# A change to a kernel

A Trainium2 kernel in raw Bass. Each change is traced through the code before it is run; then its result is given, and at the end why.

## The inputs

From the reference program:

~~~python
D_MODEL = 1024
BATCH = 1
SEQ = 1024
DEPTH = 1
HEAD_DIM = 64
N_ATT_HEADS = 6
N_KV_GROUPS = 2
ATT_WIDTH = N_ATT_HEADS * HEAD_DIM
KV_WIDTH = N_KV_GROUPS * HEAD_DIM
N_IDX_HEADS = 8
IDX_DIM = 32
TOPK_MAX = 256
Q_BLOCK = 128
CONV_CHANNELS = 384
SHORT_CONV_K = 3
N_CROSS_HEADS = 4
CROSS_WIDTH = N_CROSS_HEADS * HEAD_DIM
MEM_LEN = 256
N_BRANCHES = 3
D_FF = 2816
FFN_CONV_K = 3
ROPE_THETA = 500000.0
ROPE_FRACTION = 4
NORM_EPS = 1e-6
PROJ_SIZES = (ATT_WIDTH, KV_WIDTH, KV_WIDTH, N_IDX_HEADS * IDX_DIM, IDX_DIM, N_IDX_HEADS,
              3 * CONV_CHANNELS, CROSS_WIDTH, N_BRANCHES * D_MODEL)
PROJ_WIDTH = sum(PROJ_SIZES)
N_MIXERS = 2
N_MEM = 256
MEM_HEADS = 4
MEM_HD = 64
SB_HEADS = 12
SB_HD = 64
SB_BLOCK = 128
HG_HEADS = 6
HG_DK = 128
HG_DV = 128
HG_CHUNK = 64
D_FF_2 = 4 * D_MODEL
D_MIX = SB_HEADS * SB_HD + MEM_HEADS * MEM_HD
SB_PROJ = 3 * SB_HEADS * SB_HD + MEM_HEADS * MEM_HD
N_LAYERS_A = (DEPTH + N_MIXERS - 1) // N_MIXERS
LN_EPS = 1e-5
def setup_inputs(seed=0):
    out = dict(first_inputs(seed))
    for name, value in second_inputs(seed + 1).items():
        if name != "x":
            out[name + "_2"] = value
    return out
def setup_inputs(seed=0):
    import zlib
    import numpy as np
    out = dict(_drawn_inputs(seed))
    spreads = {}
    factors = {'b_gate': 8.0, 'g_mem': 8.0, 'g_ffn': 4.074, 'g_final': 2.702, 'ln_ffn_b_2': 2.782}
    for name, (base, spread) in spreads.items():
        noise = np.random.default_rng([zlib.crc32(name.encode()), seed]).standard_normal(out[name].shape)
        drawn = base * np.exp(spread * noise) if base else spread * noise
        out[name] = __import__('jax').numpy.asarray(drawn.astype(out[name].dtype))
    for name, factor in factors.items():
        out[name] = (out[name] * factor).astype(out[name].dtype)
    return out
~~~

## The kernel

This version passes the check below. Parts that the changes do not touch are left out, as marked.

~~~python
from contextlib import ExitStack
import numpy as np
import concourse.bass as bass
from concourse import mybir
F32 = mybir.dt.float32
F32R = mybir.dt.float32r
ACT = mybir.ActivationFunctionType
ALU = mybir.AluOpType
AX = mybir.AxisListType
P = 128
S = 1024
D = 1024
KB = D // P
TB = S // P
MEM = 256
HD = 64
ATT_H, GROUPS = 6, 2
IDX_H, IDX_D = 8, 32
TOPK = 256
CONV = 384
FF, FF2 = 2816, 4096
SB_H = 12
FB, FB2 = FF // P, FF2 // P
FG = 4
EPS_RMS, EPS_LN = 1e-6, 1e-5
ALPHA = 2.0 ** 0.25
SCALE = HD ** -0.5
IDX_SCALE = (IDX_H * IDX_D) ** -0.5
NEG = -1e30
TAKEN = -3e38
BIG_E = 2.0 ** 60
RAW = 2
T_KI = 0
T_QI = 1
T_K = 3
T_Q = 4
T_V = 7
T_MEM = 8
T_CONV = 14
T_GATE = 23
T_ATT = T_GATE + 4 * KB
T_WO = T_ATT + KB // 2
T_FF = T_WO + KB
FULL, REST = FB // FG, FB % FG
FF_TILES = 2 * FG + KB // 2
T_KV2 = T_FF + FULL * FF_TILES
T_REST = T_KV2 + 4
T_MEM2 = T_REST + 2 * REST + KB // 2
T_SB = T_MEM2 + 2
# ... lines 50 to 53 left out
TILES = T_FF2 + FF2_GROUPS * FF2_TILES
FF_USES = 2 * FG + KB
U_KV2 = T_FF + FULL * FF_USES
U_REST = U_KV2 + 4
U_MEM2 = U_REST + 2 * REST + KB
U_SB = U_MEM2 + 2
# ... lines 60 to 68 left out
SMALL_N = _at
ROUNDS = TOPK // 8
IDX_STEPS = (TB - TOPK // P) * IDX_H
DSA_STEPS = TB * ATT_H
IDX_S = S - TOPK
STACK = 3 * IDX_D
MATRICES = ("ident", "ones", "swap_att", "swap_idx", "rep_ki", "rep_swap_ki", "causal_q", "strict_add", "neg_later",
            "neg_earlier")
def stick_plan():
    return [(hh, th, a, max(0, a * P - 512 * th)) for th in range(2) for a in range(4 * th + 3, -1, -1)
            for hh in range(2)]
PLAN = stick_plan()
NS = len(PLAN)
BODY = 2 * NS
CARRIES = np.cumsum([PLAN[n % NS][2] > 0 for n in range(BODY)]).tolist()
BETWEEN = {0: (0, 0, 2), 1: (0, 2, 4), **{n: (0, n + 2, n + 3) for n in range(2, 6)},
           9: (1, 0, 2), 10: (1, 2, 4), 11: (1, 4, 6), 12: (1, 6, 7), 13: (1, 7, 8),
           15: (2, 0, 2), **{n: (2, n - 14, n - 13) for n in range(16, 22)}}
SPLIT_STEPS = (1, 7, 15)
SUM_LAG, PV_LAG = 3, 5
COPY_V, TURN_V, SPLIT_V, COPY_K, COPY_Q = 6, 7, 8, 14, 22
def score_at(i):
    return P * (i * (i + 1) // 2)
def repeat(eng, n, body):
    body(0)
    with eng.Fori(1, n) as i:
        body(i)
def build(nc, io, out):
    with ExitStack() as ctx:
        base = (nc.sbuf_base + 31) // 32 * 32
        def at(name, shape, dtype, kib):
            return nc.alloc_sbuf_tensor_at(name, shape, dtype, offset=base + int(kib * 1024))
        def sem(name):
            return ctx.enter_context(nc.semaphore(name))
        def pair(name):
            return [sem(f"{name}{s}") for s in range(2)]
# ... lines 105 to 109 left out
        T = at("T", [P, 4, S], F32, 88)
# ... lines 111 to 116 left out
        Y0 = 112
# ... lines 118 to 120 left out
        score = at("score", [P, score_at(TB)], F32, Y0 + 20)
        rope_tab = at("rope_tab", [P, 4, S], F32, Y0 + 20)
        x_in = at("x_in", [P, KB, S], F32, Y0 + 38)
        qi_f = at("qi_f", [P, 2, S], F32, Y0 + 38)
        ki_f = at("ki_f", [P, S], F32, Y0 + 46)
        qc_f = at("qc_f", [P, 2, S], F32, Y0 + 98)
        m_hi = at("m_hi", [P, KB, MEM], F32R, Y0 + 74)
        m_lo = at("m_lo", [P, KB, MEM], F32R, Y0 + 82)
        ym_f = at("ym_f", [P, 2, S], F32, Y0 + 74)
        ym_hi = at("ym_hi", [P, 2, S], F32R, Y0 + 58)
        ym_lo = at("ym_lo", [P, 2, S], F32R, Y0 + 66)
        km_f = at("km_f", [P, 2, MEM], F32, Y0 + 90)
        vm_f = at("vm_f", [P, 2, MEM], F32, Y0 + 92)
        vm_t = at("vm_t", [P, 2, MEM], F32, Y0 + 94)
        m_in = at("m_in", [P, KB, MEM], F32, Y0 + 98)
# ... lines 136 to 152 left out
        y2_f = at("y2_f", [P, KB, S], F32, Y0 + 38)
# ... lines 154 to 159 left out
        out_low = at("out_low", [HD, 2, 512], F32, Y0 + 32)
# ... lines 161 to 164 left out
        def par(name, k=0):
            return small[:, SMALL[name] + k:SMALL[name] + k + 1]
# ... lines 167 to 173 left out
        dense = ctx.enter_context(nc.psum_tensor("dense", [P, 2, S], F32))
        side = ctx.enter_context(nc.psum_tensor("side", [P, 2, S], F32))
# ... lines 176 to 180 left out
        x_loaded = [sem(f"x_loaded{c}") for c in range(4)]
        mem_loaded, mem2_loaded = sem("mem_loaded"), sem("mem2_loaded")
        met = {e: sem(f"met_{e}") for e in ("pe", "act", "dve")}
        squares, squares_used = sem("squares_ready"), sem("squares_used")
        sum_ready, own_ready = sem("sum_ready"), sem("own_sums_ready")
        std_ready, diag_ready, spread_ready = sem("std_ready"), sem("diagonals_ready"), sem("spread_ready")
        scaled, shifted = sem("scaled_ready"), sem("shifted_ready")
# ... lines 188 to 213 left out
        pv_done, low_ready, y_copied = sem("stick_pv_done"), sem("stick_low_parts_ready"), sem("stick_heads_copied")
        x_spilled, x_returned = sem("x_spilled"), [sem(f"x_returned{n}") for n in range(2)]
        spill_gate = nc.dram_tensor("spill_gate", [KB, P, S], F32).ap()
        spill_x = nc.dram_tensor("spill_x", [P, KB, S], F32).ap()
        spill_part = nc.dram_tensor("spill_part", [KB, P, S], F32).ap()
        block = ctx.enter_context(nc.Block())
        def out_bank(hh, c0=0):
            return dense[:, 1, 512 * hh + c0:512 * hh + 512]
        def sum_bank(hh, c0=0):
            return side[:, 0, 512 * hh + c0:512 * hh + 512]
        def z_bank(n, c0=0):
            return side[:, 1, 512 * (n % 2) + c0:512 * (n % 2) + 512]
        def sp_strip(n):
            return sp_ring[:, n % 4, PLAN[n % NS][3]:512]
        def z_strip(n):
            return z_ring[:, n % 6, PLAN[n % NS][3]:512]
        def group_end(n):
            hh, th, a, _ = PLAN[n % NS]
            return 2 * (n // NS) + th if hh == 1 and a == 0 else None
        def emptied(eng, u, i=0, per=0):
            eng.wait_ge(sums_free[u % 2], i * (per // 2) + (u // 2 + 1))
        def meet(eng, me, count):
            count[0] += 1
            eng.drain().then_inc(met[me], 1)
            for other in met:
                if other != me:
                    eng.wait_ge(met[other], count[0])
        @block.sync
        def _(sp):
            sp.dma_start(m_in[:, :, :], io["mem_t"]).then_inc(mem_loaded, 16)
            sp.dma_start(small[:, :], io["small"]).then_inc(consts_in, 16)
            for name in MATRICES[:2]:
                sp.dma_start(mats[name][:, :], io[name]).then_inc(consts_in, 16)
            for r in range(RAW):
                sp.dma_start(raw[:, r, :], io["w_stream"][r]).then_inc(weights_loaded[r], 16)
            for name in MATRICES[2:]:
                sp.dma_start(mats[name][:, :], io[name]).then_inc(tables_in, 16)
            sp.dma_start(rope_tab[:, :, :], io["rope_tab"]).then_inc(tables_in, 16)
            sp.dma_start(stack_in[:, :], io["stack_mats"]).then_inc(tables_in, 16)
            with sp.Fori(1, TILES // RAW) as i:
                for r in range(RAW):
                    sp.wait_ge(weights_split, i * RAW + (r - RAW + 1))
                    sp.dma_start(raw[:, r, :], io["w_stream"][bass.ds(i * RAW + r, 1)].rearrange("a p k -> p (a k)")
                                 ).then_inc(weights_loaded[r], 16)
            for r in range(TILES % RAW):
                t = TILES // RAW * RAW + r
                sp.wait_ge(weights_split, t - RAW + 1)
                sp.dma_start(raw[:, r, :], io["w_stream"][t]).then_inc(weights_loaded[r], 16)
        CONSTS, TABLES = 16 * 3, 16 * len(MATRICES)
        @block.gpsimd
        def _(pool):
            def split(t, r, loads):
                pool.wait_ge(weights_loaded[r], loads)
                pool.tensor_tensor(w_hi[:, r % 2, :], raw[:, r, :], zero[:, 0:1].broadcast_to([P, D]), ALU.add).then_inc(weights_rounded, 1)
                pool.wait_ge(weights_rounded, t + 1)
                pool.tensor_tensor(w_lo[:, r % 2, :], raw[:, r, :], w_hi[:, r % 2, :].bitcast(F32), ALU.subtract
                                   ).then_inc(weights_split, 1)
            pool.memset(zero[:, :], 0.0)
            pool.drain()
            for r in range(RAW):
                if r >= 2:
                    pool.wait_ge(tile_done, r - 1)
                split(r, r, 16)
            def split_tiles(begin, end):
                def one(t):
                    pool.wait_ge(tile_done, t - 1)
                    split(t, t % RAW, 16 * (t // RAW) + 16)
                if begin % RAW:
                    one(begin)
                with pool.Fori(-(-begin // RAW), end // RAW) as i:
                    for r in range(RAW):
                        pool.wait_ge(tile_done, i * RAW + (r - 1))
                        split(i * RAW + r, r, i * 16 + 16)
                if end % RAW:
                    one(end - 1)
# ... lines 289 to 325 left out
        def _(pe):
            met_n, norm_n = [0], {"sq": 0, "mean": 0, "diag": 0}
            def halves(psum, s, width=S):
                return [psum[:, s, c:min(c + 512, width)] for c in range(0, width, 512)]
            def product(slot, outs, hi, lo, blocks, at_block=0, ready=None, begin=0, end=True):
                for b in range(begin, blocks):
                    w = slice(P * (at_block + b), P * (at_block + b) + P)
                    stop = end and b == blocks - 1
                    if ready is not None:
                        pe.wait_ge(ready, b + 1)
                    for c, o in enumerate(outs):
                        x = slice(c * 512, c * 512 + o.shape[-1])
# ... lines 338 to 342 left out
                return last
            def tile(t, u, hi=a_hi, lo=a_lo, blocks=KB, width=S, at_block=0, ready=None, i=0, per=(0, 0),
                     done=tile_done):
                s = u % 2
                if u >= 2:
                    pe.wait_ge(sums_free[s], i * (per[1] // 2) + u // 2)
                pe.wait_ge(weights_split, i * per[0] + (t + 1))
                product(t % 2, halves(dense, s, width), hi, lo, blocks, at_block, ready).then_inc(done, 1)
            def two_tiles(t, u, ready):
                for m in range(2):
                    if u + m >= 2:
                        pe.wait_ge(sums_free[(u + m) % 2], (u + m) // 2)
                pe.wait_ge(weights_split, t + 2)
                for b in range(KB):
                    pe.wait_ge(ready, b + 1)
                    for m in range(2):
                        last = product((t + m) % 2, halves(dense, (u + m) % 2), a_hi, a_lo, b + 1, begin=b, end=b == KB - 1)
                        if b == KB - 1:
                            last.then_inc(tile_done, 1)
            def sum_part(k, src, width, at=0):
                for c in range(0, width, 512):
                    e = min(width, c + 512)
                    last = pe.matmul(side[:, at, c:e], ones[:, :], src[:, c:e], start=k == 0, stop=k == KB - 1,
                                     skip_group_check=True)
                return last
            def squares_part(k, width=S):
                pe.wait_ge(squares, norm_n["sq"] + k + 1)
                sum_part(k, T[:, k % 2, 0:width], width).then_inc(squares_used if k < KB - 1 else sum_ready, 1)
            def rms(width, begin=0):
                for k in range(begin, KB):
                    squares_part(k, width)
                norm_n["sq"] += KB
                pe.wait_ge(diag_ready, norm_n["diag"] + 1)
                norm_n["diag"] += 1
                for c in range(0, width, 512):
                    e = min(width, c + 512)
                    last = pe.matmul(side[:, 1, c:e], ones[:, :], T[:, 2, c:e], start=True, stop=True)
                last.then_inc(spread_ready, 1)
            def residual_sum(k, u):
                emptied(pe, u + k)
                last = sum_part(k, x_res[:, k, :], S, at=1)
                if k == KB - 1:
                    last.then_inc(sum_ready, 1)
            pe.wait_ge(consts_in, CONSTS)
            rms(MEM)
            rms(S)
            def turn(n, src, matrices):
                for m, (v, matrix) in enumerate(matrices):
                    if m == 0:
                        emptied(pe, n)
                    if v >= 2:
                        pe.wait_ge(turn_free[v % 2], v // 2)
                    for c in range(0, S, 512):
                        last = pe.matmul(side[:, v % 2, c:c + 512], matrix[:, :], src[:, c:c + 512], start=True, stop=True)
                    last.then_inc(turned, 1)
            for t in range(T_KI, T_MEM):
                if t == 0:
                    two_tiles(t, t, parts["h"][1])
                    pe.wait_ge(tables_in, TABLES)
                elif t >= 2:
                    tile(t, t)
                if t == 1:
                    turn(0, T[:, 0, :], [(0, mats["rep_ki"]), (1, mats["rep_swap_ki"])])
                    pe.wait_ge(turn_free[0], 1)
                    for b in range(TB):
                        last = pe.matmul(side[:, 0, b * IDX_H:b * IDX_H + IDX_H], T[:, 0, b * P:b * P + P],
                                         small[:, SMALL["pick_wi"]:SMALL["pick_wi"] + IDX_H], start=True, stop=True,
                                         skip_group_check=True)
                    last.then_inc(turned, 1)
                elif t >= 2:
                    turn(t - 1, T[:, (t - 1) % 2, :], [(t + 1, mats["swap_idx" if t - 1 < T_K else "swap_att"])])
            emptied(pe, T_V)
            pe.wait_ge(turn_free[1], 4)
            for b in range(TB):
                last = pe.transpose(side[:, 1, b * P:b * P + P], T[:, T_V % 2, b * P:b * P + P], ident[:, :])
            last.then_inc(turned, 1)
# ... lines 419 to 433 left out
            def memory_block(t, b):
                if b == 0:
                    pe.wait_ge(sums_free[t % 2], t // 2)
                    pe.wait_ge(weights_split, t + 1)
                own = t < T_MEM + 4
                last = product(t % 2, halves(dense, t % 2, MEM if own else S), m_hi if own else a_hi, m_lo if own else a_lo,
                               b + 1, begin=b, end=b == KB - 1)
                if b == KB - 1:
                    last.then_inc(tile_done, 1)
            pe.wait_ge(parts["mem"][1], KB)
            for n in range(IDX_STEPS):
                i, h = TOPK // P + n // IDX_H, n % IDX_H
# ... lines 446 to 454 left out
            def probs_turn(n, n0, blocks):
                pe.wait_ge(lg_p, n0 + n + 1)
                if n >= 2:
                    pe.wait_ge(lg_oc, n0 + n - 1)
                for b in range(blocks):
                    last = pe.transpose(dense[:, n % 2, b * P:b * P + P], T[:, n % 2, b * P:b * P + P], ident[:, :])
                last.then_inc(lg_t, 1)
# ... lines 462 to 598 left out
            def turn_values(i, p, sums=dense[:, 0, :]):
                pe.wait_ge(v_copied, i * 2 + (p + 1))
                for b in range(TB):
                    last = pe.transpose(sums[:, b * P:b * P + P], sv_t[:, b * P:b * P + P], ident[:, :])
                last.then_inc(v_turned, 1)
            def stick_pairs(i, end=False):
                for n in range(BODY + PV_LAG):
                    if n < BODY:
# ... lines 607 to 609 left out
                        if n % NS == 0:
                            pe.wait_ge(qk_split, i * 4 + (2 * pr + 2))
                        if n >= 2:
                            pe.wait_ge(z_copied, i * BODY + (n - 1))
# ... lines 614 to 635 left out
                                  skip_group_check=True).then_inc(later_ready, 1)
                    if n >= PV_LAG:
                        m = n - PV_LAG
                        pr, (hh, th, a, c0) = m // NS, PLAN[m % NS]
                        first = a == 4 * th + 3
                        if first and m >= 2:
                            pe.wait_ge(y_copied, i * 8 + 2 * (2 * pr + th))
                        pe.wait_ge(w_split, i * BODY + (m + 1))
                        o = out_bank(hh, c0)
                        pe.matmul(o, sv[:, pr, a, hh, :], stick_hi[:, m % 2, c0:512], start=first, stop=False,
                                  skip_group_check=True)
                        pe.matmul(o, sv[:, pr, a, hh, :], stick_lo[:, m % 2, c0:512], start=False, stop=a == 0,
                                  skip_group_check=True).then_inc(pv_done, 1)
                    if n < BODY and not (end and n >= NS):
                        if n % NS in BETWEEN:
                            project(i, n // NS + 1, *BETWEEN[n % NS])
                        elif n % NS == TURN_V:
                            turn_values(i, n // NS + 1)
                pe.wait_ge(y_copied, i * 8 + 8)
            project(0, 0, 0, 0, KB)
            project(0, 0, 1, 0, KB, sums=dense[:, 1, :])
# ... lines 657 to 677 left out
                residual_sum(k, u_last)
            rms(S)
            meet(pe, "pe", met_n)
        @block.scalar
        def _(act):
            met_n, norm_n = [0], {"used": 0, "own": 0, "scaled": 0}
            def rms_squares(src, width, ready):
                for k in range(KB):
                    ready(k)
                    if k >= 2:
                        act.wait_ge(squares_used, norm_n["used"] + k - 1)
                    act.activation(T[:, k % 2, 0:width], src(k), ACT.Square).then_inc(squares, 1)
                norm_n["used"] += KB - 1
            def root(blocks, eps):
                norm_n["own"] += 1
                act.wait_ge(own_ready, norm_n["own"])
                act.activation(std[:, 0:blocks], own_sum[:, 0:blocks], ACT.Sqrt, bias=eps, scale=1.0 / D).then_inc(std_ready, 1)
            def round_scaled(dst, src, which, shift=None):
                for k in range(KB):
                    act.wait_ge(scaled, norm_n["scaled"] + k + 1)
                    if shift is not None:
                        act.activation(x_res[:, k, :], src(k), ACT.Identity, bias=par(shift, k)).then_inc(shifted, 1)
                        act.drain()
                        if dst is None:
                            act.dma_start(out[:, k, :], x_res[:, k, :]).then_inc(out_stored, 16)
                        else:
                            act.activation(dst[:, k, :], x_res[:, k, :], ACT.Copy).then_inc(parts[which][0], 1)
                    else:
                        act.activation(dst[:, k, :], src(k), ACT.Copy).then_inc(parts[which][0], 1)
                norm_n["scaled"] += KB
            for c in range(4):
                act.dma_start(x_in[:, 2 * c:2 * c + 2, :], io["x_t"][:, 2 * c:2 * c + 2, :]).then_inc(x_loaded[c], 16)
            act.wait_ge(consts_in, CONSTS)
            rms_squares(lambda k: m_in[:, k, :], MEM, lambda k: act.wait_ge(mem_loaded, 16))
            root(MEM // P, EPS_RMS)
            round_scaled(m_hi, lambda k: m_in[:, k, :], "mem")
            rms_squares(lambda k: x_in[:, k, :], S, lambda k: act.wait_ge(x_loaded[k // 2], 16))
            root(TB, EPS_RMS)
            round_scaled(a_hi, lambda k: x_in[:, k, :], "h")
            for t in range(T_KI, T_MEM):
                act.wait_ge(tile_done, t + 1)
                if t >= 2:
                    act.wait_ge(roped, t - 1)
                act.activation(T[:, t % 2, :], dense[:, t % 2, :], ACT.Copy).then_inc(sums_free[t % 2], 1)
            meet(act, "act", met_n)
            def memory_copy(t, u, n, qc):
                act.wait_ge(tile_done, t + 1)
                dst, width = (km_f[:, n, :], MEM) if n < 2 else (vm_t[:, n - 2, :], MEM) if n < 4 else (qc[:, n - 4, :], S)
                act.activation(dst, dense[:, u % 2, 0:width], ACT.Copy).then_inc(sums_free[u % 2], 1)
            act.activation(ki_hi[:, :], ki_f[:, :], ACT.Copy).then_inc(idx_round, 1)
            for t in range(2):
                act.activation(qi_hi[:, t, :], qi_f[:, t, TOPK:S], ACT.Copy).then_inc(idx_round, 1)
            for n in range(IDX_H + 1):
                act.wait_ge(stacked, n + 1)
                act.activation(ki_stack[0:STACK, :] if n == 0 else qi_stack[0:STACK, n - 1, :],
                               side[0:STACK, n % 2, 0:S if n == 0 else IDX_S], ACT.Copy).then_inc(stack_copied, 1)
            for n in range(IDX_STEPS):
                i = TOPK // P + n // IDX_H
# ... lines 736 to 765 left out
            def copy_turned(n, n0, width):
                act.wait_ge(lg_t, n0 + n + 1)
                if n >= 2:
                    act.wait_ge(lg_o, n0 + n - 1)
                act.activation(T[:, 2 + n % 2, 0:width], dense[:, n % 2, 0:width], ACT.Copy).then_inc(lg_tc, 1)
# ... lines 771 to 826 left out
            def fetch(j):
                act.dma_start(back[:, 2 * (j % 2), :], spill_gate[j]).then_inc(fetched[j % 2], 16)
                act.dma_start(back[:, 2 * (j % 2) + 1, :], spill_part[j]).then_inc(fetched[j % 2], 16)
# ... lines 830 to 844 left out
            def gated(i, t0, n_f, f0, per):
# ... lines 846 to 850 left out
                for f in range(n_f):
# ... lines 852 to 862 left out
                    act.wait_ge(product_ready, i * FG + (f0 + f + 1))
                    act.activation(b_hi[:, f, :], T[:, 2 * (f % 2), :], ACT.Copy).then_inc(parts["hidden"][0], 1)
            gu = [T_FF]
            repeat(act, FULL, lambda i: gated(i, T_FF, FG, 0, FF_TILES))
# ... lines 867 to 880 left out
            def take(i, p, c, sums=dense[:, 0, :]):
                act.wait_ge(tile_done, i * 6 + (T_SB + 3 * p + c + 1))
                if c == 0:
                    act.activation(sv_t[:, :], sums, ACT.Copy).then_inc(v_copied, 1)
                elif c == 1:
                    act.activation(sk_hi[:, p % 2, :], sums, ACT.Copy).then_inc(qk_rounded, 1)
                else:
                    act.activation(sq_hi[:, p % 2, :], sums, ACT.Copy, scale=SCALE).then_inc(qk_rounded, 1)
            def stick_pairs(i, end=False):
                for n in range(BODY + PV_LAG + 1):
                    e = n - PV_LAG - 1
                    if e >= 0 and group_end(e) is not None:
                        act.wait_ge(pv_done, i * BODY + (e + 1))
                        for hh in range(2):
                            last = act.activation(out_low[:, hh, :], out_bank(hh)[HD:P, :], ACT.Copy)
                        last.then_inc(low_ready, 1)
                    if n < BODY:
                        act.wait_ge(z_ready, i * BODY + (n + 1))
                        act.activation(sp_strip(n), z_bank(n, PLAN[n % NS][3]), ACT.Exp).then_inc(e_ready, 1)
                    if 1 <= n <= BODY:
                        m = n - 1
                        act.wait_ge(e_clip, i * BODY + (m + 1))
                        act.activation(sp_strip(m), sp_strip(m), ACT.Ln, bias=1.0).then_inc(ln_ready, 1)
                    if n < BODY:
                        if n >= 6:
                            act.wait_ge(w_split, i * BODY + (n - 5))
                        act.activation(z_strip(n), z_bank(n, PLAN[n % NS][3]), ACT.Copy).then_inc(z_copied, 1)
                    if SUM_LAG <= n < BODY + SUM_LAG:
                        m = n - SUM_LAG
                        act.wait_ge(arg_ready, i * BODY + (m + 1))
                        act.activation(z_strip(m), z_strip(m), ACT.Exp).then_inc(w_ready, 1)
                    if n < BODY and not (end and n >= NS) and n % NS in (COPY_V, COPY_K, COPY_Q):
                        if n == NS + COPY_V:
                            act.wait_ge(y_copied, i * 8 + 4)
                        take(i, n // NS + 1, (COPY_V, COPY_K, COPY_Q).index(n % NS))
            for c in range(3):
# ... lines 917 to 924 left out
            for k in range(KB):
                act.activation(a_hi[:, k, :], y2_f[:, k, :], ACT.Copy).then_inc(parts["y2"][0], 1)
            def layer_norm(dst, which, shift):
                for k in range(KB):
                    act.wait_ge(centred, cen[0] + k + 1)
                    if k >= 2:
                        act.wait_ge(squares_used, norm_n["used"] + k - 1)
                    act.activation(T[:, k % 2, :], x_res[:, k, :], ACT.Square).then_inc(squares, 1)
                cen[0] += KB
                norm_n["used"] += KB - 1
                root(TB, EPS_LN)
                round_scaled(dst, lambda k: T[:, (0, 1, 3)[k % 3], :], which, shift)
            cen = [0]
            layer_norm(a_hi, "x3", "ln1_b")
            def squared_relu(i):
                for f in range(FG):
                    act.wait_ge(squared, i * FG + (f + 1))
                    act.activation(b_hi[:, f, :], T[:, f, :], ACT.Copy).then_inc(parts["hidden2"][0], 1)
            repeat(act, FF2_GROUPS, squared_relu)
            layer_norm(None, None, "ln2_b")
# ... lines 945 to 947 left out
        def _(dve):
            met_n, norm_n = [0], {"sum": 0, "std": 0, "shift": 0}
            def inverse_std(blocks):
                norm_n["std"] += 1
                norm_n["sum"] += 1
                dve.wait_ge(sum_ready, norm_n["sum"])
                for b in range(blocks):
                    t = slice(b * P, b * P + P)
                    last = dve.tensor_tensor_reduce(out=T[:, 2, t], in0=side[:, 0, t], in1=ident[:, :], scale=1.0, scalar=0.0,
                                                    op0=ALU.mult, op1=ALU.add, accum_out=own_sum[:, b:b + 1])
                last.then_inc(own_ready, 1)
                dve.wait_ge(std_ready, norm_n["std"])
                dve.reciprocal(rstd[:, 0:blocks], std[:, 0:blocks])
                dve.drain()
                for b in range(blocks):
                    last = dve.tensor_scalar(T[:, 2, b * P:b * P + P], ident[:, :], rstd[:, b:b + 1], None, ALU.mult)
                last.then_inc(diag_ready, 1)
                dve.wait_ge(spread_ready, norm_n["std"])
            def low(dst, k, src, which, n):
                dve.wait_ge(parts[which][0], n)
                dve.tensor_tensor(dst[1], src, dst[0].bitcast(F32), ALU.subtract).then_inc(parts[which][1], 1)
            def scale_all(src, dst, gain, which, hi, lo, width, ring=0, lag=1):
                for k in range(KB + lag):
                    if k < KB:
                        if ring and k >= ring:
                            dve.wait_ge(parts[which][1], k - ring + 1)
                        dve.scalar_tensor_tensor(dst(k), src(k), par(gain, k), side[:, 1, 0:width], ALU.mult, ALU.mult
                                                 ).then_inc(scaled, 1)
                    if k >= lag and which is not None:
                        m = k - lag
                        low((hi[:, m, :], lo[:, m, :]), m, dst(m), which, m + 1)
            dve.wait_ge(consts_in, CONSTS)
            dve.wait_ge(mem_loaded, 16)
            inverse_std(MEM // P)
            scale_all(lambda k: m_in[:, k, :], lambda k: m_in[:, k, :], "g_mem", "mem", m_hi, m_lo, MEM)
            for c in range(4):
                dve.wait_ge(x_loaded[c], 16)
            inverse_std(TB)
            scale_all(lambda k: x_in[:, k, :], lambda k: x_in[:, k, :], "g_mix", "h", a_hi, a_lo, S)
            dve.wait_ge(tables_in, TABLES)
            def rotate(t, tab, dst, n_turned, v):
                dve.wait_ge(turned, n_turned)
                dve.tensor_tensor(T[:, 2 + t % 2, :], side[:, v % 2, :], rope_tab[:, tab + 1, :], ALU.mult
                                  ).then_inc(turn_free[v % 2], 1)
                dve.tensor_tensor(T[:, t % 2, :], T[:, t % 2, :], rope_tab[:, tab, :], ALU.mult)
                dve.drain()
                dve.tensor_tensor(dst, T[:, t % 2, :], T[:, 2 + t % 2, :], ALU.add).then_inc(roped, 1)
            dve.wait_ge(turned, 1)
            dve.tensor_tensor(T[:, 3, :], side[:, 0, :], rope_tab[:, 0, :], ALU.mult).then_inc(turn_free[0], 1)
# ... lines 997 to 1033 left out
            def topk_round():
                for i in range(TOPK // P, TB):
                    dve.max(best[:, i - TOPK // P, :], score[:, score_at(i):score_at(i + 1)])
                dve.drain()
                for i in range(TOPK // P, TB):
                    sc = score[:, score_at(i):score_at(i + 1)]
                    dve.match_replace(sc, best[:, i - TOPK // P, :], sc, TAKEN)
                dve.drain()
# ... lines 1042 to 1141 left out
            def third(k):
                return T[:, (0, 1, 3)[k % 3], :]
# ... lines 1144 to 1149 left out
            def down(i, t0, u0, per, n0):
                for n in range(KB):
                    u = u0 + n
                    if n % 2 == 0:
                        dve.wait_ge(first_done, i * (KB // 2) + (n0 + n // 2 + 1))
                    else:
                        dve.wait_ge(tile_done, i * per + (t0 + n // 2 + 1))
                    dve.tensor_tensor(x_res[:, n, :], x_res[:, n, :], dense[:, u % 2, :], ALU.add
                                      ).then_inc(sums_free[u % 2], 1)
# ... lines 1159 to 1192 left out
            def take_values(i, p, sums=dense[:, 0, :]):
                values = sums.rearrange("p (b e d) -> p b e d", b=TB, e=2)
                hi, lo = sv[:, p % 2, :, :, 0:HD], sv[:, p % 2, :, :, HD:P]
                dve.wait_ge(v_turned, i * 2 + (p + 1))
                dve.tensor_copy(hi, values).then_inc(v_rounded, 1)
                dve.wait_ge(v_rounded, i * 2 + (p + 1))
                dve.tensor_tensor(lo, values, hi.bitcast(F32), ALU.subtract).then_inc(v_split, 1)
            def take(i, p, c, sums=dense[:, 0, :]):
                dve.wait_ge(qk_rounded, i * 4 + (2 * p + c))
                if c == 1:
                    dve.tensor_tensor(sk_lo[:, p % 2, :], sums, sk_hi[:, p % 2, :].bitcast(F32), ALU.subtract
                                      ).then_inc(qk_split, 1)
                else:
                    dve.scalar_tensor_tensor(sq_lo[:, p % 2, :], sums, SCALE, sq_hi[:, p % 2, :].bitcast(F32),
                                             ALU.mult, ALU.subtract).then_inc(qk_split, 1)
            def stick_pairs(i, end=False):
                for n in range(BODY + PV_LAG + 1):
# ... lines 1210 to 1224 left out
                    if SUM_LAG <= n < BODY + SUM_LAG:
                        m = n - SUM_LAG
                        hh, th, a, c0 = PLAN[m % NS]
                        dve.wait_ge(later_ready, i * BODY + (m + 1))
                        dve.tensor_tensor(z_strip(m), z_strip(m), sum_bank(hh, c0), ALU.add).then_inc(arg_ready, 1)
                    e = n - PV_LAG - 1
                    if e >= 0 and group_end(e) is not None:
                        pr, th = divmod(group_end(e), 2)
                        tk = slice(512 * th, 512 * th + 512)
                        dve.wait_ge(low_ready, i * 4 + (group_end(e) + 1))
                        for hh in range(2):
                            r = slice(HD * hh, HD * hh + HD)
                            dst = (y2_f[r, bass.ds(i * 2 + pr, 1), tk].rearrange("p a s -> p (a s)")
                                   if not isinstance(i, int) else y2_f[r, 2 * i + pr, tk])
                            dve.tensor_tensor(dst, out_bank(hh)[0:HD, :], out_low[:, hh, :], ALU.add).then_inc(y_copied, 1)
                    if n < BODY:
                        dve.wait_ge(e_ready, i * BODY + (n + 1))
                        dve.tensor_scalar(sp_strip(n), sp_strip(n), BIG_E, None, ALU.min).then_inc(e_clip, 1)
                    if 1 <= n <= BODY:
                        m = n - 1
                        dve.wait_ge(z_copied, i * BODY + (m + 1))
# ... lines 1246 to 1268 left out
            def layer_norm(gain, which):
                norm_n["sum"] += 1
                dve.wait_ge(sum_ready, norm_n["sum"])
                for k in range(KB):
                    dve.scalar_tensor_tensor(x_res[:, k, :], side[:, 1, :], -1.0 / D, x_res[:, k, :], ALU.mult, ALU.add
# ... lines 1274 to 1288 left out
            def squared_relu(i):
                for f in range(FG):
                    u = U_FF2 + f
                    dve.wait_ge(tile_done, i * FF2_TILES + (T_FF2 + f + 1))
                    dve.tensor_scalar(T[:, f, :], dense[:, u % 2, :], 0.0, None, ALU.max)
                    dve.drain()
                    dve.tensor_tensor(T[:, f, :], dense[:, u % 2, :], T[:, f, :], ALU.mult).then_inc(squared, 1)
                    dve.drain().then_inc(sums_free[u % 2], 1)
                    dve.wait_ge(parts["hidden2"][0], i * FG + (f + 1))
                    dve.tensor_tensor(b_lo[:, f, :], T[:, f, :], b_hi[:, f, :].bitcast(F32), ALU.subtract
                                      ).then_inc(parts["hidden2"][1], 1)
                down(i, T_FF2 + FG, U_FF2 + FG, FF2_TILES, 12 + FULL * KB // 2 + KB // 2)
# ... lines 1301 to 1303 left out
def blocks_of(w, rows, cols):
    return np.stack([w[r][:, cols] for r in rows], axis=1)
# ... lines 1306 to 1308 left out
    def put(*parts):
        at = 0
        for w, rows, cols in parts:
            b = blocks_of(w, rows, cols)
            tiles[n[0], :, at:at + b.shape[1], :b.shape[2]] = b
            at += b.shape[1]
        n[0] += 1
    def rows(*ks):
        return [slice(P * k, P * k + P) for k in ks]
# ... lines 1318 to 1321 left out
    def cols(o, j=0):
        return slice(o + P * j, o + P * j + P)
# ... lines 1324 to 1376 left out
    def partner(d, half):
        return np.where(d % (8 * half) < half, d + half, d - half)
    def swap(half):
        m = np.zeros((P, P))
        turn = r[r % (8 * half) < 2 * half]
        m[partner(turn, half), turn] = 1
        return m
# ... lines 1384 to 1405 left out
    def put(name, a):
        s[:, SMALL[name]:SMALL[name] + a.shape[1]] = a
    def by_block(v):
        return v.reshape(-1, P).T
    for name, src in (("g_mix", "g_mix"), ("g_mem", "g_mem"), ("g_ffn", "g_ffn"), ("ln1_g", "ln_mix_g_2"),
                      ("ln1_b", "ln_mix_b_2"), ("ln2_g", "ln_ffn_g_2"), ("ln2_b", "ln_ffn_b_2")):
# ... lines 1412 to 1419 left out
def kernel(**inputs):
# ... lines 1421 to 1423 left out
    def turned(a):
        return np.ascontiguousarray(a[0].reshape(-1, KB, P).transpose(2, 1, 0))
# ... lines 1426 to 1428 left out
    io = {k: nc.dram_tensor("in_" + k, a.shape, F32, kind="ExternalInput").ap() for k, a in arrays.items()}
    out = nc.dram_tensor("out_t", (P, KB, S), F32, kind="ExternalOutput").ap()
# ... lines 1431 to 1435 left out
~~~

## The check

Each version is built for the chip and then run in the instruction-level simulator with its race detector on. The run must end, and the outputs must be finite and agree with the reference within bounds. A version can fail by a data race, a semaphore race, a deadlock, NaN or inf, wrong values, a read of memory that it has not written, or a refusal by the build. The simulator fills memory that was never written with NaN and refuses most reads of bytes that still belong to an earlier tile. The race detector takes semaphore waits and drains, with what follows from them, as order. Queue order serves between TensorE's matmuls and transposes, except in the row-tile case below; on another engine it does not order a compute instruction's write after an earlier compute instruction's read, whatever the distance. It also counts as data races, when nothing orders them, two engines on one PSUM bank and 32-partition quadrant, reads included; two matmuls from different row tiles of one tiling mode into one bank and quadrant; and two Pool instructions in which different Q7 cores both read or both write the same 16 partitions, the cores being counted from each operand's start partition. A wait on an engine's compute instruction covers its earlier compute instructions. Most reads of SBUF or PSUM bytes last written under another tensor's name are refused, padding included.

## Change 1, to the kernel above

~~~diff
--- before.py
+++ after.py
@@ -124,6 +124,7 @@
         qi_f = at("qi_f", [P, 2, S], F32, Y0 + 38)
         ki_f = at("ki_f", [P, S], F32, Y0 + 46)
         qc_f = at("qc_f", [P, 2, S], F32, Y0 + 98)
+        mem_squares = at("mem_squares", [P, KB, MEM], F32, Y0 + 90)
         m_hi = at("m_hi", [P, KB, MEM], F32R, Y0 + 74)
         m_lo = at("m_lo", [P, KB, MEM], F32R, Y0 + 82)
         ym_f = at("ym_f", [P, 2, S], F32, Y0 + 74)
@@ -229,7 +230,7 @@
             return z_ring[:, n % 6, PLAN[n % NS][3]:512]
         def group_end(n):
             hh, th, a, _ = PLAN[n % NS]
-            return 2 * (n // NS) + th if hh == 1 and a == 0 else None
+            return 4 * (n // NS) + 2 * th + hh if a == 0 else None
         def emptied(eng, u, i=0, per=0):
             eng.wait_ge(sums_free[u % 2], i * (per // 2) + (u // 2 + 1))
         def meet(eng, me, count):
@@ -240,12 +241,14 @@
                     eng.wait_ge(met[other], count[0])
         @block.sync
         def _(sp):
-            sp.dma_start(m_in[:, :, :], io["mem_t"]).then_inc(mem_loaded, 16)
             sp.dma_start(small[:, :], io["small"]).then_inc(consts_in, 16)
             for name in MATRICES[:2]:
                 sp.dma_start(mats[name][:, :], io[name]).then_inc(consts_in, 16)
+            for c in range(4):
+                sp.dma_start(x_in[:, 2 * c:2 * c + 2, :], io["x_t"][:, 2 * c:2 * c + 2, :]).then_inc(x_loaded[c], 16)
             for r in range(RAW):
                 sp.dma_start(raw[:, r, :], io["w_stream"][r]).then_inc(weights_loaded[r], 16)
+            sp.dma_start(m_in[:, :, :], io["mem_t"]).then_inc(mem_loaded, 16)
             for name in MATRICES[2:]:
                 sp.dma_start(mats[name][:, :], io[name]).then_inc(tables_in, 16)
             sp.dma_start(rope_tab[:, :, :], io["rope_tab"]).then_inc(tables_in, 16)
@@ -365,9 +368,10 @@
                     last = pe.matmul(side[:, at, c:e], ones[:, :], src[:, c:e], start=k == 0, stop=k == KB - 1,
                                      skip_group_check=True)
                 return last
-            def squares_part(k, width=S):
+            def squares_part(k, width=S, src=None):
                 pe.wait_ge(squares, norm_n["sq"] + k + 1)
-                sum_part(k, T[:, k % 2, 0:width], width).then_inc(squares_used if k < KB - 1 else sum_ready, 1)
+                sum_part(k, T[:, k % 2, :] if src is None else src[:, k, :], width
+                         ).then_inc(squares_used if k < KB - 1 else sum_ready, 1)
             def rms(width, begin=0):
                 for k in range(begin, KB):
                     squares_part(k, width)
@@ -384,7 +388,6 @@
                 if k == KB - 1:
                     last.then_inc(sum_ready, 1)
             pe.wait_ge(consts_in, CONSTS)
-            rms(MEM)
             rms(S)
             def turn(n, src, matrices):
                 for m, (v, matrix) in enumerate(matrices):
@@ -399,9 +402,13 @@
                 if t == 0:
                     two_tiles(t, t, parts["h"][1])
                     pe.wait_ge(tables_in, TABLES)
+                    for k in range(KB):
+                        squares_part(k, MEM, mem_squares)
                 elif t >= 2:
                     tile(t, t)
-                if t == 1:
+                if t == 2:
+                    rms(MEM, begin=KB)
+                    pe.wait_ge(scaled, 2 * KB)
                     turn(0, T[:, 0, :], [(0, mats["rep_ki"]), (1, mats["rep_swap_ki"])])
                     pe.wait_ge(turn_free[0], 1)
                     for b in range(TB):
@@ -409,7 +416,7 @@
                                          small[:, SMALL["pick_wi"]:SMALL["pick_wi"] + IDX_H], start=True, stop=True,
                                          skip_group_check=True)
                     last.then_inc(turned, 1)
-                elif t >= 2:
+                if t >= 2:
                     turn(t - 1, T[:, (t - 1) % 2, :], [(t + 1, mats["swap_idx" if t - 1 < T_K else "swap_att"])])
             emptied(pe, T_V)
             pe.wait_ge(turn_free[1], 4)
@@ -639,7 +646,7 @@
                         pr, (hh, th, a, c0) = m // NS, PLAN[m % NS]
                         first = a == 4 * th + 3
                         if first and m >= 2:
-                            pe.wait_ge(y_copied, i * 8 + 2 * (2 * pr + th))
+                            pe.wait_ge(y_copied, i * 8 + (4 * pr + 2 * th + hh - 1))
                         pe.wait_ge(w_split, i * BODY + (m + 1))
                         o = out_bank(hh, c0)
                         pe.matmul(o, sv[:, pr, a, hh, :], stick_hi[:, m % 2, c0:512], start=first, stop=False,
@@ -681,9 +688,12 @@
         @block.scalar
         def _(act):
             met_n, norm_n = [0], {"used": 0, "own": 0, "scaled": 0}
-            def rms_squares(src, width, ready):
+            def rms_squares(src, width, ready, dst=None):
                 for k in range(KB):
                     ready(k)
+                    if dst is not None:
+                        act.activation(dst[:, k, :], src(k), ACT.Square).then_inc(squares, 1)
+                        continue
                     if k >= 2:
                         act.wait_ge(squares_used, norm_n["used"] + k - 1)
                     act.activation(T[:, k % 2, 0:width], src(k), ACT.Square).then_inc(squares, 1)
@@ -705,20 +715,19 @@
                     else:
                         act.activation(dst[:, k, :], src(k), ACT.Copy).then_inc(parts[which][0], 1)
                 norm_n["scaled"] += KB
-            for c in range(4):
-                act.dma_start(x_in[:, 2 * c:2 * c + 2, :], io["x_t"][:, 2 * c:2 * c + 2, :]).then_inc(x_loaded[c], 16)
             act.wait_ge(consts_in, CONSTS)
-            rms_squares(lambda k: m_in[:, k, :], MEM, lambda k: act.wait_ge(mem_loaded, 16))
-            root(MEM // P, EPS_RMS)
-            round_scaled(m_hi, lambda k: m_in[:, k, :], "mem")
             rms_squares(lambda k: x_in[:, k, :], S, lambda k: act.wait_ge(x_loaded[k // 2], 16))
             root(TB, EPS_RMS)
             round_scaled(a_hi, lambda k: x_in[:, k, :], "h")
+            rms_squares(lambda k: m_in[:, k, :], MEM, lambda k: act.wait_ge(mem_loaded, 16), mem_squares)
             for t in range(T_KI, T_MEM):
                 act.wait_ge(tile_done, t + 1)
                 if t >= 2:
                     act.wait_ge(roped, t - 1)
                 act.activation(T[:, t % 2, :], dense[:, t % 2, :], ACT.Copy).then_inc(sums_free[t % 2], 1)
+                if t == 1:
+                    root(MEM // P, EPS_RMS)
+                    round_scaled(m_hi, lambda k: m_in[:, k, :], "mem")
             meet(act, "act", met_n)
             def memory_copy(t, u, n, qc):
                 act.wait_ge(tile_done, t + 1)
@@ -891,9 +900,8 @@
                     e = n - PV_LAG - 1
                     if e >= 0 and group_end(e) is not None:
                         act.wait_ge(pv_done, i * BODY + (e + 1))
-                        for hh in range(2):
-                            last = act.activation(out_low[:, hh, :], out_bank(hh)[HD:P, :], ACT.Copy)
-                        last.then_inc(low_ready, 1)
+                        hh = group_end(e) % 2
+                        act.activation(out_low[:, hh, :], out_bank(hh)[HD:P, :], ACT.Copy).then_inc(low_ready, 1)
                     if n < BODY:
                         act.wait_ge(z_ready, i * BODY + (n + 1))
                         act.activation(sp_strip(n), z_bank(n, PLAN[n % NS][3]), ACT.Exp).then_inc(e_ready, 1)
@@ -977,13 +985,13 @@
                         m = k - lag
                         low((hi[:, m, :], lo[:, m, :]), m, dst(m), which, m + 1)
             dve.wait_ge(consts_in, CONSTS)
-            dve.wait_ge(mem_loaded, 16)
-            inverse_std(MEM // P)
-            scale_all(lambda k: m_in[:, k, :], lambda k: m_in[:, k, :], "g_mem", "mem", m_hi, m_lo, MEM)
             for c in range(4):
                 dve.wait_ge(x_loaded[c], 16)
             inverse_std(TB)
             scale_all(lambda k: x_in[:, k, :], lambda k: x_in[:, k, :], "g_mix", "h", a_hi, a_lo, S)
+            dve.wait_ge(mem_loaded, 16)
+            inverse_std(MEM // P)
+            scale_all(lambda k: m_in[:, k, :], lambda k: m_in[:, k, :], "g_mem", "mem", m_hi, m_lo, MEM)
             dve.wait_ge(tables_in, TABLES)
             def rotate(t, tab, dst, n_turned, v):
                 dve.wait_ge(turned, n_turned)
@@ -1229,14 +1237,12 @@
                         dve.tensor_tensor(z_strip(m), z_strip(m), sum_bank(hh, c0), ALU.add).then_inc(arg_ready, 1)
                     e = n - PV_LAG - 1
                     if e >= 0 and group_end(e) is not None:
-                        pr, th = divmod(group_end(e), 2)
-                        tk = slice(512 * th, 512 * th + 512)
-                        dve.wait_ge(low_ready, i * 4 + (group_end(e) + 1))
-                        for hh in range(2):
-                            r = slice(HD * hh, HD * hh + HD)
-                            dst = (y2_f[r, bass.ds(i * 2 + pr, 1), tk].rearrange("p a s -> p (a s)")
-                                   if not isinstance(i, int) else y2_f[r, 2 * i + pr, tk])
-                            dve.tensor_tensor(dst, out_bank(hh)[0:HD, :], out_low[:, hh, :], ALU.add).then_inc(y_copied, 1)
+                        pr, th, hh = group_end(e) // 4, group_end(e) // 2 % 2, group_end(e) % 2
+                        r, tk = slice(HD * hh, HD * hh + HD), slice(512 * th, 512 * th + 512)
+                        dst = (y2_f[r, bass.ds(i * 2 + pr, 1), tk].rearrange("p a s -> p (a s)") if not isinstance(i, int)
+                               else y2_f[r, 2 * i + pr, tk])
+                        dve.wait_ge(low_ready, i * 8 + (group_end(e) + 1))
+                        dve.tensor_tensor(dst, out_bank(hh)[0:HD, :], out_low[:, hh, :], ALU.add).then_inc(y_copied, 1)
                     if n < BODY:
                         dve.wait_ge(e_ready, i * BODY + (n + 1))
                         dve.tensor_scalar(sp_strip(n), sp_strip(n), BIG_E, None, ALU.min).then_inc(e_clip, 1)
~~~

### Trace

1. The diff, in order.
   - `mem_squares` is added: [P, 8, 256] F32, 8 KiB at Y0+90.
   - `group_end` now numbers (pair, th, hh) from 0 to 7 per body.
   - SP loads x (`x_loaded`) before the weights, and `m_in` after them.
   - PE: `squares_part` takes a source. The memory norm moves after x's: its squares follow tiles 0 and 1, and its spread follows tile 2. `turn(0)` and the `pick_wi` matmuls move from t=1 to t=2, behind `pe.wait_ge(scaled, 2 * KB)`.
   - PE: the stick wait becomes `4 * pr + 2 * th + hh - 1`.
   - ACT: x squares come first, memory squares go to `mem_squares`, and memory root and rounding run at t=1. `out_low` is filled one head at a time.
   - DVE: the x norm precedes the memory norm, and the stick evacuation handles one head at a time against `low_ready` i*8.

2. Space and names. `mem_squares` covers Y0+90 to Y0+98. `m_lo` ends at 90, `m_in` starts at 98 and `x_in` ends at 70. `km_f`, `vm_f` and `vm_t` share the bytes later. ACT writes each block with `act.activation(dst[:, k, :], src(k), ACT.Square)`, and PE reads it after `squares` reaches 9+k. Its first access is a write, under its own name. Some allocations are left out, so their overlap cannot be examined.

3. Norm counts. `rms(S)` leaves `norm_n["sq"]` at 8. The memory blocks wait for 9 to 16. Seven `squares_used` increments bring that semaphore to 14, matching ACT's `norm_n["used"] += KB - 1` run twice. The last block takes `sum_ready` to 2, which `inverse_std(MEM // P)` awaits. `rms(MEM, begin=KB)` sends no squares, raises "sq" to 16 and waits `diag_ready` 2. All agree.

4. Does a memory sum overwrite `side[:, 0]` while DVE reads it for x? `two_tiles` waits `parts["h"][1]` up to 8 first, and DVE increments that only after `inverse_std(TB)` and the scaling. Both side slots are then idle.

5. Can the new order deadlock?
   - DVE needs `std_ready` 2. ACT supplies it at t=1, after `tile_done` 2, which comes from `two_tiles`.
   - PE's tile 2 needs `sums_free[0]` 1, from ACT at t=0, and `weights_split` 3; Pool's third split needs `tile_done` 1.
   - PE then spreads to `side[:, 1]`. DVE scales to `scaled` 16 while ACT, still in its t=1 trip, rounds each block for `low`.
   - Every wait has an earlier supplier, so no cycle appears.

6. PSUM after the spread: `turn(0)` writes `side[:, 1]`, which DVE reads while scaling. `pe.wait_ge(scaled, 2 * KB)` covers all eight readers. `side[:, 0]` was read before `diag_ready` 2. Nothing collides here.

7. The small buffers. DVE rewrites `own_sum` after `std_ready` 1, which follows ACT's first read. ACT rewrites `std` after `own_ready` 2, later than DVE's reciprocal. `T[:, 2]` is rewritten after `spread_ready` 1. DVE overwrites `m_in` only after `sum_ready` 2, which follows all of ACT's Square reads.

8. `T[:, 0]` across the moved turn. At t=0 ACT copies tile 0 there. Its readers are the two `turn(0)` matmul groups and the picks, `pe.matmul(side[:, 0, b * IDX_H:...], T[:, 0, b * P:b * P + P], ...)`. ACT overwrites it at t=2 after `act.wait_ge(tile_done, 3)` and `act.wait_ge(roped, 1)`. What orders the picks before that write?

9. Before the change PE ran turn(0), picks, then `tile(2, 2)`. A wait on tile 2's increment therefore covered the picks; the Trainium skill (TensorE) says matmuls start and complete in program order. Now PE runs `tile(2, 2)`, spread, turn(0), picks. `tile_done` reaches 3 before any of those reads, so that wait no longer protects them.

10. `roped` 1 remains. Tile 0's first product is printed: it waits `turned` 1 and frees `turn_free[0]`. The second needs `turned` 2, and their sum can complete then. The picks raise `turned` to 3. The first `roped` increment lies in lines left out, so whether it follows a wait for `turned` 3 is not visible. The rotated key sum needs only values 1 and 2, and no printed wait ties it to the picks. If it carries the increment directly, ACT may write `T[:, 0]` while the picks read it.

11. Could another wait close it? PE holds the picks until `turn_free[0]` is 1, which delays them further. ACT's `scaled` waits end at 16, before turn(0). `turn(2)` waits `turn_free[0]` 2, but that orders PE, not ACT. No printed line closes the gap. The turned tile is different for t=3: `tile(3, 3)` follows turn(1), so `tile_done` 4 covers `T[:, 1]`.

12. Stick groups. PLAN has 24 entries with a=0 at 6, 7, 22 and 23, so `group_end` gives 0, 1, 2, 3, then 4 to 7 in the second pair. A new group g reuses group g-2's bank and needs count g-1; the wait is exactly that. At m=8 (g=2) it asks for 1, which DVE supplies in its trip 12. At m=9 it asks for 2, supplied in trip 13. PE reaches them in trips 13 and 14. Across bodies, `pe.wait_ge(y_copied, i * 8 + 8)` covers g=0 and g=1.

13. Stick banks. `out_bank(0)` and `out_bank(1)` are separate 2 KiB banks, so reading one head while PE finishes the other is no conflict. On one bank ACT reads, `low_ready` orders DVE, and `y_copied` orders PE's next write. `out_low[:, hh]` is rewritten only after the next group's `pv_done`, which followed that `y_copied`. `low_ready` gains 8 per body, matching i*8. ACT's wait for i*8+4 still means all of pair 0.

14. Loads. SP alone increments each `x_loaded[c]` and `mem_loaded`, and every consumer waits the full 16. The moved DMAs write unused buffers. This hunk closes.

15. Weighing. Counts, banks and the stick split hold. The exposed place is ACT's t=2 write of `T[:, 0]` against PE's pick matmuls, whose cover by `tile_done` was lost by moving them behind tile 2. It stays safe only if the unseen first `roped` increment follows `turned` 3. The likelier arrangement makes it a read and a write with nothing ordering them, so the forecast is a data race, with real doubt left by the omitted lines.

Verdict before the run: it fails with a data race (chance of passing: 42 in 100).

### Result

The version passed the check.

## Why change 1 passed

A near version failed with a data race:

~~~text
RaceCondition: Single-core race (core 0)
WRITE(mem_squares_77) without proper synchronization with prior op READ(x_in_73) which is DVE instruction #40, but this WRITE is only synchronized with DVE instructions through #39.
Prior Instruction I-12771 : DVE TensorTensor wait:S[h_rounded]>=7 out=[dt.float32r@a_lo_53_set+6144:[[8192, 128], [1, 1024]]] in=[dt.float32@x_in_73_set+6144:[[8192, 128], [1, 1024]], dt.float32@a_hi_52_set+6144:[[8192, 128], [1, 1024]]] op=AluOpType.subtract  update:S[h_split]++1
[cut]
~~~

From that version to this one:

~~~diff
--- before.py
+++ after.py
@@ -125,5 +125,5 @@
         ki_f = at("ki_f", [P, S], F32, Y0 + 46)
         qc_f = at("qc_f", [P, 2, S], F32, Y0 + 98)
-        mem_squares = at("mem_squares", [P, KB, MEM], F32, Y0 + 58)
+        mem_squares = at("mem_squares", [P, KB, MEM], F32, Y0 + 90)
         m_hi = at("m_hi", [P, KB, MEM], F32R, Y0 + 74)
         m_lo = at("m_lo", [P, KB, MEM], F32R, Y0 + 82)
~~~

The easiest break is where ACT's early `mem_squares` writes land. ACT issues `act.activation(dst[:, k, :], src(k), ACT.Square)` right after `round_scaled(a_hi, ...)`. Its last wait on DVE there is `scaled` 8. With `lag=1`, DVE issues the scale of k=7, then the `low` of m=6, then that of m=7. `scaled` 8 therefore covers neither of the last two `low` reads of `x_in`.

The near version put the 8 KiB at Y0+58. `x_in` spans Y0+38 to Y0+70 in 4 KiB blocks, so those bytes were blocks 5 and 6. The message names the `low` of block 6: `x_in` +6144, wait `h_rounded` >=7, DVE #40, with the write ordered only through #39.

The line that keeps this version right is `mem_squares = at(..., Y0 + 90)`. It spans Y0+90 to Y0+98, past `x_in`, exactly between `m_lo`'s end and `m_in`'s start. Of the printed tensors only `km_f`, `vm_f` and `vm_t` share it, and ACT's copies into `km_f` and `vm_t` follow `meet`. PE reads it only after `squares` 9 to 16.

The rule comes from the message and the check: a wait on a DVE instruction covers earlier ones, never the next. The simulator's pass does not settle the chip.

The trace in hindsight. The forecast was wrong. Steps 10 and 11 rightly left the question open; step 15 turned it into a race: "The likelier arrangement makes it a read and a write with nothing ordering them". The printed code shows that `tile_done` 3 no longer covers the picks, and that ACT also waits `roped` 1. It does not show what precedes that increment, so an arrangement was assumed and no fault was shown. The clean run means the picks were ordered before ACT's write; likely the first `roped` increment follows a wait for `turned` 3.

Step 2 had the address facts that matter, `x_in` ending at 70 against a start of 90. It never asked which DVE reads were still open when ACT began the squares. The printed `lag=1` loop shows that `scaled` 8 leaves the last two `low` reads open, which makes the new offset the deciding line. The recounts in steps 3, 7, 12 and 13 hold.

To carry over. When a new scratch buffer is written earlier than before, compare its byte range with every tensor still being read, and count exactly which reads the writer's last wait covers; a lagging reader can fall just outside it.
